# A change to a kernel

A Trainium2 kernel in Tile. Each change is traced through the code before it is run; then its result is given, and at the end why.

## The inputs

From the reference program:

~~~python
D_MODEL = 2048
BATCH = 1
SEQ = 256
DEPTH = 1
A_HEADS = 8
A_HEAD_DIM = 128
A_WIDTH = A_HEADS * A_HEAD_DIM
MOBA_BLOCK = 256
MOBA_TOPK = 3
MOBA_Q_CHUNK = 16
ROPE_THETA = 500000.0
ROPE_DIM = A_HEAD_DIM // 4
R_HEADS = 8
R_KEY_DIM = 128
R_VAL_DIM = 128
R_KWIDTH = R_HEADS * R_KEY_DIM
R_VWIDTH = R_HEADS * R_VAL_DIM
R_CHUNK = 64
N_BRANCH = 2
D_FF = 4 * D_MODEL
D_IN = 3 * A_WIDTH + 2 * R_KWIDTH + 2 * R_VWIDTH + N_BRANCH * D_MODEL
EPS = 1e-6
kernel_name = "hybrid_moba_hgrn2_gated_merge_block"
_drawn_inputs = setup_inputs
def setup_inputs(seed: int = 0) -> dict:
    key = jax.random.key(seed)
    ks = jax.random.split(key, 16)
    f32 = jnp.float32
    def nrm(k, shape, fan_in):
        return jax.random.normal(k, shape, f32) * (fan_in ** -0.5)
    def gain(k, shape):
        return 1.0 + 0.02 * jax.random.normal(k, shape, f32)
    return {
        "x": jax.random.normal(ks[0], (BATCH, SEQ, D_MODEL), f32),
        "w_in": nrm(ks[1], (DEPTH, D_MODEL, D_IN), D_MODEL),
        "b_gate": 0.02 * jax.random.normal(ks[2], (DEPTH, N_BRANCH, D_MODEL), f32),
        "attn_norm_g": gain(ks[3], (DEPTH, D_MODEL)),
        "q_norm_g": gain(ks[4], (DEPTH, A_HEAD_DIM)),
        "k_norm_g": gain(ks[5], (DEPTH, A_HEAD_DIM)),
        "hgrn_lb_logits": 0.5 * jax.random.normal(ks[6], (DEPTH + 1, R_KWIDTH), f32),
        "hgrn_out_norm_g": gain(ks[7], (DEPTH, R_VAL_DIM)),
        "w_up_a": nrm(ks[8], (DEPTH, A_WIDTH, D_MODEL), A_WIDTH),
        "w_up_r": nrm(ks[9], (DEPTH, R_VWIDTH, D_MODEL), R_VWIDTH),
        "w_out": nrm(ks[10], (DEPTH, D_MODEL, D_MODEL), D_MODEL),
        "mlp_norm_g": gain(ks[11], (DEPTH, D_MODEL)),
        "w_mlp1": nrm(ks[12], (DEPTH, D_MODEL, D_FF), D_MODEL),
        "w_mlp2": nrm(ks[13], (DEPTH, D_FF, D_MODEL), D_FF),
    }
def setup_inputs(seed=0):
    import zlib
    import numpy as np
    out = dict(_drawn_inputs(seed))
    spreads = {}
    factors = {'b_gate': 8.0,
     'attn_norm_g': 7.369,
     'q_norm_g': 8.0,
     'k_norm_g': 8.0,
     'hgrn_lb_logits': 2.976,
     'hgrn_out_norm_g': 31.956,
     'mlp_norm_g': 9.127}
    for name, (base, spread) in spreads.items():
        noise = np.random.default_rng([zlib.crc32(name.encode()), seed]).standard_normal(out[name].shape)
        drawn = base * np.exp(spread * noise) if base else spread * noise
        out[name] = jnp.asarray(drawn.astype(out[name].dtype))
    for name, factor in factors.items():
        out[name] = (out[name] * factor).astype(out[name].dtype)
    return out
~~~

## The kernel

This version passes the check below.

~~~python
from contextlib import ExitStack
import numpy as np
import concourse.bass as bass
import concourse.tile as tile
from concourse import mybir
from concourse._compat import with_exitstack
F32 = mybir.dt.float32
F32R = mybir.dt.float32r
I32 = mybir.dt.int32
AF = mybir.ActivationFunctionType
OP = mybir.AluOpType
AX = mybir.AxisListType
P = 128
T = 256
D = 2048
KD = D // P
NH = 8
FF = 8192
EPS = 1e-6
NEG = -1e30
UW = 2048
LEVELS = 8
WARM = 8
@with_exitstack
def layer_kernel(ctx: ExitStack, tc: tile.TileContext, xT, vecs, wv, wm, wg, wu, wo, w1, w2, cf, cm, out):
    nc = tc.nc
    cp = ctx.enter_context(tc.tile_pool(name="const", bufs=1))
    wp = ctx.enter_context(tc.tile_pool(name="weights", bufs=3))
    dp = ctx.enter_context(tc.tile_pool(name="spill", bufs=1, space=bass.MemoryType.DRAM))
    catp = ctx.enter_context(tc.tile_pool(name="cat", bufs=1))
    early = ExitStack()
    pool = {
        "g": early.enter_context(tc.tile_pool(name="gen", bufs=20)),
        "s": early.enter_context(tc.tile_pool(name="small", bufs=3)),
        "m": early.enter_context(tc.tile_pool(name="pmain", bufs=4, space=bass.MemoryType.PSUM)),
        "p": early.enter_context(tc.tile_pool(name="pside", bufs=4, space=bass.MemoryType.PSUM)),
    }
    cnt = [0]
    def uid(s):
        cnt[0] += 1
        return f"{s}_{cnt[0]}"
    def g4(s, shape=(P, 1024), dt=F32):
        return pool["g"].tile(list(shape), dt, tag="g", name=uid(s))
    def s1(s, dt=F32, n=256):
        return pool["s"].tile([P, n], dt, tag=f"s{n}", name=uid(s), bufs=6 if n == 256 else 3)
    def bank(s, where="p"):
        return pool[where].tile([P, 512], F32, tag="b", name=uid(s))
    units = []
    for u in range(16):
        units.append(wv[u])
    for u in range(40):
        units.append(wm[u])
    for u in range(16):
        units.append(wg[u])
    for u in range(16):
        units += [wm[40 + u], wu[u]]
    for u in range(16):
        units.append(wo[u])
    MLP = len(units)
    def rows(k, b):
        half, s, q = k // 8, k // 4 % 2, k % 4
        at = 32 * half + 8 * b
        w = w2[at : at + 8].rearrange("(u s) p f -> s p u f", s=2)[s]
        return w[:, :, q * 512 : (q + 1) * 512]
    split = {}
    raws = {}
    def pieces(u):
        n = 4 if u < 2 else 2 if u < 6 else 1
        w = UW // n
        return [slice(i * w, (i + 1) * w) for i in range(n)]
    def load(u):
        if u >= len(units) or u in raws:
            return
        raws[u] = wp.tile([P, UW], F32, tag="raw", name=f"raw{u}")
        for s in pieces(u):
            if u < 4:
                load_x(u, s)
            nc.sync.dma_start(raws[u][:, s], units[u][:, s])
    xr = []
    def load_x(c, s):
        if s.start == 0:
            xr.append(g4("xr", (P, 4, T)))
        if s.start % 1024 == 0:
            k = slice(s.start // 512, s.start // 512 + 2)
            nc.sync.dma_start(xr[c][:, k, :], xT[c][:, k, :])
    def two_parts(u):
        return [wp.tile([P, UW], F32R, tag=n, name=f"{n}{u}") for n in ("hi", "lo")]
    def cut(u):
        if u >= len(units):
            return
        raw = raws.pop(u)
        hi, lo = two_parts(u)
        for s in pieces(u):
            if u < 4:
                parts_of_x(range(4 * u + s.start // 512, 4 * u + s.stop // 512))
            nc.scalar.activation(hi[:, s], raw[:, s], AF.Copy)
            nc.vector.tensor_sub(lo[:, s], raw[:, s], hi[:, s].bitcast(F32))
        split[u] = (hi, lo)
    AHEAD = 2
    done = [0]
    later = []
    def ahead(u):
        if u < MLP:
            load(u)
            cut(u)
        elif u - MLP < len(later):
            split[u] = later[u - MLP][0]()
    def unit():
        u = done[0]
        done[0] += 1
        ahead(u + AHEAD)
        return split.pop(u)
    side = []
    budget = [0.0]
    def step(allow=2.8):
        budget[0] = min(allow, budget[0] + allow)
        for s in list(side[:2]):
            if budget[0] <= 0:
                break
            c = next(s, None)
            if c is None:
                side.remove(s)
            else:
                budget[0] -= c
    def drain():
        while side:
            for s in list(side):
                if next(s, None) is None:
                    side.remove(s)
    NV = 16 + 16 + 32 + 3 + 16
    vt = cp.tile([P, NV], F32, name="vt")
    nc.scalar.dma_start(vt, vecs)
    warm = pool["g"].tile([P, 512], F32R, tag="g", name="warm")
    nc.vector.memset(warm.bitcast(F32), 0.0)
    pwarm = bank("pwarm")
    for i in range(WARM):
        nc.tensor.matmul(pwarm, warm[:, :P], warm, start=True, stop=True)
    first = cp.tile([P, 1], F32, name="first")
    nc.scalar.activation(first, warm[:, :1].bitcast(F32), AF.Copy)
    for u in range(3):
        load(u)
    ident = cp.tile([P, P], F32, name="ident")
    ahead_consts = pool["s"].tile([P, 768], F32, name="consts", bufs=1)
    cmask = ahead_consts[:, :256]
    rope = ahead_consts[:32, 256:768]
    eye32 = cp.tile([P, 32], I32, name="eye32")
    left = cp.tile([P, 5, 16], I32, name="left")
    def load_consts():
        nc.sync.dma_start(ident, cf[:, :128])
        nc.sync.dma_start(cmask, cf[:, 128:384])
        nc.sync.dma_start(rope, cf[:32, 384:896])
        for b in range(4):
            r = slice(32 * b, 32 * b + 32)
            nc.sync.dma_start(eye32[r], cm[r, 32 * b : 32 * b + 32])
            m = cm[r, 128:].rearrange("p (v c) -> p v c", v=5)
            nc.sync.dma_start(left[r], m[:, :, 16 * b : 16 * b + 16])
    g_in = vt[:, 0:16]
    g_mlp = vt[:, 16:32]
    b_gate = vt[:, 32:64].rearrange("p (a k) -> p a k", a=2)
    g_q, g_k, g_o = (vt[:, 64 + i : 65 + i] for i in range(3))
    lbl = vt[:, 67:83].rearrange("p (a h) -> p a h", a=2)
    ones_r = cp.tile([P, P], F32R, name="ones_r")
    nc.vector.memset(ones_r.bitcast(F32), 1.0)
    ones = cp.tile([P, P], F32, name="ones")
    nc.vector.memset(ones, 1.0)
    eps_t = cp.tile([P, 1], F32, name="eps_t")
    nc.vector.memset(eps_t, EPS)
    lsc_t = cp.tile([P, 1], F32, name="lsc_t")
    nc.vector.memset(lsc_t, float(-0.5 * np.log(128.0)))
    xcat = catp.tile([P, KD, 512], F32R, tag="cat", name="xcat")
    def parts_of_x(ks):
        for k in ks:
            src = xr[k // 4][:, k % 4, :]
            nc.scalar.activation(xcat[:, k, :T], src, AF.Copy, scale=g_in[:, k : k + 1])
            nc.vector.scalar_tensor_tensor(
                xcat[:, k, T:], src, g_in[:, k : k + 1], xcat[:, k, :T].bitcast(F32), op0=OP.mult, op1=OP.subtract
            )
    for u in range(2):
        cut(u)
    def rms_rows(ps, dst, n):
        nc.scalar.activation(dst, ps, AF.Sqrt, scale=1.0 / n, bias=eps_t)
        nc.vector.reciprocal(dst, dst)
    rstd = cp.tile([P, T], F32, name="rstd")
    rcol = cp.tile([P, 2], F32, name="rcol")
    lb = cp.tile([P, 2, NH], F32, name="lb")
    def prepare():
        acc = g4("acc", (P, 4, T))
        for c in range(4):
            if c == 0:
                nc.scalar.activation(acc, xr[0], AF.Square)
            else:
                sq = g4("xsq", (P, 4, T))
                nc.scalar.activation(sq, xr[c], AF.Square)
                nc.vector.tensor_add(acc, acc, sq)
            if c % 2:
                yield 1.2 * c
        ssum = s1("ssum")
        nc.vector.tensor_reduce(ssum, acc.rearrange("p k t -> p t k"), axis=AX.X, op=OP.add)
        yield 1.2
        ps = bank("ps_ss")
        for t in range(2):
            nc.tensor.matmul(ps[:, t : t + 1], ssum[:, t * P : (t + 1) * P], ones[:, :1], start=True, stop=True)
        rms_rows(ps[:, :2], rcol, D)
        ps = bank("ps_ss")
        nc.tensor.matmul(ps[:, :T], ones, ssum, start=True, stop=True)
        rms_rows(ps[:, :T], rstd, D)
        yield 2.2
        lbm = cp.tile([P, NH], F32, name="lbm")
        lbe = cp.tile([P, 2, NH], F32, name="lbe")
        nc.vector.tensor_max(lbm, lbl[:, 0, :], lbl[:, 1, :])
        for i in range(2):
            nc.vector.tensor_sub(lbe[:, i, :], lbl[:, i, :], lbm)
        nc.scalar.activation(lbe, lbe, AF.Exp)
        nc.vector.tensor_add(lbm, lbe[:, 0, :], lbe[:, 1, :])
        nc.vector.reciprocal(lbm, lbm)
        nc.vector.tensor_mul(lb[:, 0, :], lbe[:, 0, :], lbm)
        nc.vector.tensor_scalar(lb[:, 1, :], lb[:, 0, :], -1.0, 1.0, op0=OP.mult, op1=OP.add)
        yield 1.0
    vv, ii = [[g4(n, (P, 1024)) for _ in range(2)] for n in ("v", "i")]
    def leave(c, pst):
        for t in range(2):
            dst = (vv if c < 2 else ii)[t][:, (c % 2) * 512 : (c % 2 + 1) * 512]
            nc.scalar.activation(dst, pst[t], AF.Copy, scale=rcol[:, t : t + 1])
    full = []
    for c in range(4):
        pst = [bank(f"pv{t}", "m") for t in range(2)]
        for q in range(4):
            hi, lo = unit()
            hi, lo = (x.rearrange("p (k f) -> p k f", k=4) for x in (hi, lo))
            for k in range(4):
                kk = 4 * q + k
                for t in range(2):
                    xh = xcat[:, kk, t * P : (t + 1) * P]
                    xl = xcat[:, kk, T + t * P : T + (t + 1) * P]
                    nc.tensor.matmul(pst[t], xh, hi[:, k, :], start=(kk == 0), stop=False)
                    nc.tensor.matmul(pst[t], xh, lo[:, k, :], start=False, stop=False)
                    nc.tensor.matmul(pst[t], xl, hi[:, k, :], start=False, stop=(kk == KD - 1))
            if c == 0 and q == 3:
                load_consts()
                side.append(prepare())
            step(3.6)
            if q == 3 and full:
                leave(*full.pop())
        full.append((c, pst))
    leave(*full.pop())
    def ws(parts, pst=None):
        pst = pst if pst is not None else bank("pw", "m")
        n = len(parts)
        for i, (h, l, cat) in enumerate(parts):
            nc.tensor.matmul(pst, h, cat, start=(i == 0), stop=False)
        for i, (h, l, cat) in enumerate(parts):
            nc.tensor.matmul(pst[:, T:], l, cat[:, :T], start=False, stop=(i == n - 1))
        return pst
    def unit_parts(hi, lo, cats, off=0):
        return [
            (hi[:, off + k * P : off + (k + 1) * P], lo[:, off + k * P : off + (k + 1) * P], c)
            for k, c in enumerate(cats)
        ]
    def summed(pst, dst):
        c = s1("cross")
        nc.scalar.activation(c, pst[:, T:], AF.Copy)
        nc.vector.tensor_add(dst, pst[:, :T], c)
    xcats = [xcat[:, k, :] for k in range(KD)]
    def project(dst):
        pst = ws(unit_parts(*unit(), xcats))
        s = s1("s")
        summed(pst, s)
        nc.vector.tensor_mul(dst, s, rstd)
    def to_parts(dst, src, lo_engine=None):
        nc.scalar.activation(dst[0], src, AF.Copy)
        nc.vector.tensor_sub(dst[1], src, dst[0].bitcast(F32))
    orc = [None] * NH
    oac = [None] * NH
    ro = [None] * 2
    def recur(g, q, f):
        sg = g4("rsg", (P, 4, T))
        nc.scalar.activation(sg, q, AF.Sigmoid)
        nc.scalar.activation(f, f, AF.Sigmoid)
        nc.vector.tensor_mul(q, q, sg)
        yield 1.2
        for h in range(4):
            hh = 4 * g + h
            nc.vector.tensor_scalar(
                f[:, h, :], f[:, h, :], lb[:, 1, hh : hh + 1], lb[:, 0, hh : hh + 1], op0=OP.mult, op1=OP.add
            )
        ks = g4("rks", (P, 4, T))
        nc.vector.tensor_scalar(ks, f, -1.0, 1.0, op0=OP.mult, op1=OP.add)
        sd = g4("rsd", (P, 8, P))
        nc.gpsimd.memset(sd, 0.0)
        near = s1("near").rearrange("p (i t) -> p i t", i=8)
        nc.gpsimd.memset(near, 0.0)
        yield 1.5
        pd = bank("pd")
        for h in range(4):
            for t in range(2):
                for b in range(4):
                    c = slice(t * P + 32 * b, t * P + 32 * b + 32)
                    i = 2 * h + t
                    nc.tensor.matmul(
                        pd[32 * b : 32 * b + 32, i * 32 : (i + 1) * 32], ks[:, h, c], q[:, h, c], start=True, stop=True
                    )
        nc.vector.copy_predicated(
            near,
            eye32[:, None, :].to_broadcast([P, 8, 32]),
            pd[:, :256].rearrange("p (i t) -> p i t", i=8),
        )
        qp = g4("rqp", (P, 4, T))
        nc.vector.tensor_mul(qp, q, f)
        yield 2.3
        sx = g4("rsx", (P, 4, P))
        tot = f.rearrange("p h t -> p (h t)")
        for lv in range(LEVELS):
            h2 = 1 << lv
            nb = P // (2 * h2)
            pd = bank("pd")
            if lv < 7:
                for h in range(4):
                    for t in range(2):
                        i = 2 * h + t
                        if lv < 5:
                            for b in range(4):
                                c = slice(t * P + 32 * b, t * P + 32 * b + 32)
                                rhs = qp[:, h, c].rearrange("p (n a j) -> p n a j", a=2, j=h2)[:, :, 1, :]
                                dst = pd[32 * b : 32 * b + 32, i * 16 : (i + 1) * 16]
                                nc.tensor.matmul(
                                    dst.rearrange("p (n j) -> p n j", j=h2), ks[:, h, c], rhs, start=True, stop=True
                                )
                            continue
                        for n in range(nb):
                            at = n * 2 * h2
                            c = t * P + at
                            nc.tensor.matmul(
                                pd[at : at + h2, i * h2 : (i + 1) * h2],
                                ks[:, h, c : c + h2], qp[:, h, c + h2 : c + 2 * h2], start=True, stop=True,
                            )
                if lv < 5:
                    mk = left[:, lv, :].rearrange("p (n j) -> p n j", j=h2)
                    dst = near.rearrange("p i (n a j) -> p i n a j", a=2, j=h2)[:, :, :, 1, :]
                    nc.vector.copy_predicated(
                        dst,
                        mk[:, None, :, :].to_broadcast([P, 8, 16 // h2, h2]),
                        pd[:, :128].rearrange("p (i n j) -> p i n j", i=8, j=h2),
                    )
                    if lv == 4:
                        for b in range(4):
                            r = slice(32 * b, 32 * b + 32)
                            nc.scalar.activation(sd[r, :, r], near[r], AF.Copy)
                else:
                    for n in range(nb):
                        at = n * 2 * h2
                        nc.scalar.activation(
                            sd[at : at + h2, :, at + h2 : at + 2 * h2],
                            pd[at : at + h2, : 8 * h2].rearrange("p (i j) -> p i j", i=8), AF.Copy,
                        )
                kv = ks.rearrange("p h (n a j) -> p (h n) a j", a=2, j=h2)
                qv = qp.rearrange("p h (n a j) -> p (h n) a j", a=2, j=h2)
                tv = tot.rearrange("p (n a) -> p n a", a=2)
                n = kv.shape[1]
                nc.vector.tensor_mul(kv[:, :, 0, :], kv[:, :, 0, :], tv[:, :, 1:2].to_broadcast([P, n, h2]))
                nc.vector.tensor_mul(qv[:, :, 1, :], qv[:, :, 1, :], tv[:, :, 0:1].to_broadcast([P, n, h2]))
                nt = pool["s"].tile([P, n], F32, tag="tot" if n > 256 else "tots", name=uid("tot"), bufs=2)
                nc.vector.tensor_mul(nt, tv[:, :, 0], tv[:, :, 1])
                tot = nt
                yield 2.2
            else:
                for h in range(4):
                    nc.tensor.matmul(
                        pd[:, h * P : (h + 1) * P], ks[:, h, :P], qp[:, h, P:], start=True, stop=True
                    )
                nc.scalar.activation(sx, pd.rearrange("p (h t) -> p h t", h=4), AF.Copy)
                yield 0.1
        o = g4("ro", (P, 4, T))
        for b in range(2):
            po = bank("po")
            for j in range(2):
                h = 2 * b + j
                hc = slice((4 * g + h) * P, (4 * g + h + 1) * P)
                nc.tensor.matmul(po[:, j * T : j * T + P], ii[0][:, hc], sd[:, 2 * h, :], start=True, stop=True)
                nc.tensor.matmul(po[:, j * T + P : (j + 1) * T], ii[0][:, hc], sx[:, h, :], start=True, stop=False)
                nc.tensor.matmul(
                    po[:, j * T + P : (j + 1) * T], ii[1][:, hc], sd[:, 2 * h + 1, :], start=False, stop=True
                )
            nc.scalar.activation(o[:, 2 * b : 2 * b + 2, :], po.rearrange("p (h t) -> p h t", h=2), AF.Copy)
        ro[g] = o
        yield 0.1
    def head_rms(x, log_scale=0.0):
        sq = g4("sq", (P, 4, T))
        nc.scalar.activation(sq, x, AF.Square)
        yield 0.1
        sh = g4("sqh", (P, 4, T), F32R)
        nc.scalar.activation(sh, sq, AF.Copy)
        sl = g4("sql", (P, 4, T), F32R)
        nc.vector.tensor_sub(sl, sq, sh.bitcast(F32))
        yield 1.2
        for b in range(2):
            pb = bank("pb")
            hs = slice(2 * b, 2 * b + 2)
            nc.tensor.matmul(pb, ones_r, sh[:, hs, :], start=True, stop=False)
            nc.tensor.matmul(pb, ones_r, sl[:, hs, :], start=False, stop=True)
            nc.scalar.activation(
                sq[:, hs, :], pb.rearrange("p (h t) -> p h t", h=2), AF.Ln, scale=1.0 / P, bias=eps_t
            )
        nc.scalar.activation(sq, sq, AF.Exp, scale=-0.5, bias=log_scale)
        yield 0.1
        return sq
    def recur_out(g, sg):
        o = ro[g]
        rs = yield from head_rms(o)
        nc.vector.scalar_tensor_tensor(o, o, g_o, rs, op0=OP.mult, op1=OP.mult)
        nc.vector.tensor_mul(o, o, sg)
        yield 2.3
        for b in range(2):
            oc = g4("orc", (P, 2, 512), F32R)
            to_parts((oc[:, :, :T], oc[:, :, T:]), o[:, 2 * b : 2 * b + 2, :])
            for j in range(2):
                orc[4 * g + 2 * b + j] = oc[:, j, :]
        yield 1.2
    shuf = [(i + 16) % 32 for i in range(32)]
    def rotate(x):
        r = pool["g"].tile([32, 4, T], F32, tag="g", name=uid("rot"))
        nc.vector.stream_shuffle(r, x[:32], shuf)
        nc.vector.tensor_mul(x[:32], x[:32], rope[:, None, :T].to_broadcast([32, 4, T]))
        yield 2.3
        nc.vector.tensor_mul(r, r, rope[:, None, T:].to_broadcast([32, 4, T]))
        nc.vector.tensor_add(x[:32], x[:32], r)
        yield 2.3
    def attend(g, q, k):
        rq = yield from head_rms(q, lsc_t)
        nc.vector.scalar_tensor_tensor(q, q, g_q, rq, op0=OP.mult, op1=OP.mult)
        yield 1.2
        yield from rotate(q)
        rk = yield from head_rms(k)
        nc.vector.scalar_tensor_tensor(k, k, g_k, rk, op0=OP.mult, op1=OP.mult)
        yield 1.2
        yield from rotate(k)
        nmx = pool["s"].tile([P, 8], F32, tag="c8", name=uid("nmx"), bufs=8)
        sm = pool["s"].tile([P, 8], F32, tag="c8", name=uid("sm"), bufs=8)
        pt = []
        l0 = g4("l0", (P, 4, P))
        l1 = g4("l1", (P, 4, T))
        for t, l in ((0, l0), (1, l1)):
            w = (t + 1) * P
            mk = cmask[:, T - w :]
            per = 512 // w
            for b in range(4 // per):
                pl = bank("pl")
                for j in range(per):
                    h = b * per + j
                    nc.tensor.matmul(
                        pl[:, j * w : (j + 1) * w], q[:, h, t * P : (t + 1) * P], k[:, h, :w], start=True, stop=True
                    )
                nc.vector.tensor_add(
                    l[:, b * per : (b + 1) * per, :],
                    pl.rearrange("p (h s) -> p h s", h=per),
                    mk[:, None, :].to_broadcast([P, per, w]),
                )
            c = slice(4 * t, 4 * t + 4)
            nc.vector.tensor_reduce(nmx[:, c], l, axis=AX.X, op=OP.max, negate=True)
            for h in range(4):
                i = 4 * t + h
                nc.scalar.activation(
                    l[:, h, :], l[:, h, :], AF.Exp, bias=nmx[:, i : i + 1], accum_out=sm[:, i : i + 1]
                )
            yield 1.5 * (t + 1)
            nc.vector.reciprocal(sm[:, c], sm[:, c])
            nc.vector.tensor_mul(l, l, sm[:, c][:, :, None].to_broadcast([P, 4, w]))
            yield 0.6 * (t + 1) + 0.2
            for s in range(t + 1):
                ptr = bank("ptr")
                for h in range(4):
                    nc.tensor.transpose(ptr[:, h * P : (h + 1) * P], l[:, h, s * P : (s + 1) * P], ident)
                d = g4("pt", (P, 4, P))
                nc.scalar.activation(d, ptr.rearrange("p (h t) -> p h t", h=4), AF.Copy)
                pt.append(d)
            yield 0.1
        for b in range(2):
            po = bank("po")
            for j in range(2):
                h = 2 * b + j
                hc = slice((4 * g + h) * P, (4 * g + h + 1) * P)
                nc.tensor.matmul(po[:, j * T : j * T + P], vv[0][:, hc], pt[0][:, h, :], start=True, stop=True)
                nc.tensor.matmul(po[:, j * T + P : (j + 1) * T], vv[0][:, hc], pt[1][:, h, :], start=True, stop=False)
                nc.tensor.matmul(po[:, j * T + P : (j + 1) * T], vv[1][:, hc], pt[2][:, h, :], start=False, stop=True)
            oc = g4("oac", (P, 2, 512), F32R)
            to_parts((oc[:, :, :T], oc[:, :, T:]), po.rearrange("p (h t) -> p h t", h=2))
            for j in range(2):
                oac[4 * g + 2 * b + j] = oc[:, j, :]
        yield 1.2
    for g in range(2):
        q = g4("rq", (P, 4, T))
        f = g4("rf", (P, 4, T))
        for d in (q, f):
            for h in range(4):
                project(d[:, h, :])
                step()
        side.append(recur(g, q, f))
    for g in range(2):
        sg = g4("sgr", (P, 4, T))
        for h in range(4):
            project(sg[:, h, :])
            step()
        nc.scalar.activation(sg, sg, AF.Sigmoid)
        side.append(recur_out(g, sg))
    for g in range(2):
        q = g4("aq", (P, 4, T))
        k = g4("ak", (P, 4, T))
        for d in (q, k):
            for h in range(4):
                project(d[:, h, :])
                step()
        side.append(attend(g, q, k))
    ga = []
    for j in range(KD):
        if j % 4 == 0:
            gt = g4("ga", (P, 4, T))
        project(gt[:, j % 4, :])
        ga.append(gt[:, j % 4, :])
        step()
    drain()
    mcat = []
    for j in range(KD):
        gr = s1("gr")
        project(gr)
        sig = nc.scalar.activation(gr, gr, AF.Sigmoid, bias=b_gate[:, 1, j : j + 1])
        with tc.issue_after(sig.ins):
            nc.scalar.activation(ga[j], ga[j], AF.Sigmoid, bias=b_gate[:, 0, j : j + 1])
        hi, lo = unit()
        pr = ws(unit_parts(hi, lo, orc, 1024))
        pa = ws(unit_parts(hi, lo, oac, 0))
        r = s1("r")
        summed(pr, r)
        nc.vector.tensor_mul(r, r, gr)
        a = s1("a")
        summed(pa, a)
        nc.vector.tensor_mul(a, a, ga[j])
        nc.vector.tensor_add(a, a, r)
        if j % 2 == 0:
            mt = g4("mcat", (P, 2, 512), F32R)
        to_parts((mt[:, j % 2, :T], mt[:, j % 2, T:]), a)
        mcat.append(mt[:, j % 2, :])
    x2cats = []
    EIGHTHS = 8
    LAST = EIGHTHS - 1
    ucat = {}
    usum = {}
    upart = {}
    pairs = {}
    sums = [[dp.tile([P, 512], F32, name=f"sum{h}{i}") for i in range(7)] for h in range(2)]
    def raw_of(name, src):
        if name[0] == "w":
            r = wp.tile([P, UW], F32, tag="raw", name=uid(name))
        else:
            r = pool["s"].tile([P, UW], F32, tag="raw2", name=uid(name), bufs=2)
        if len(src.shape) == 2:
            nc.sync.dma_start(r, src)
        else:
            nc.sync.dma_start(r.rearrange("p (u f) -> p u f", u=4), src)
        return r
    def halves(r):
        hi, lo = two_parts(uid("w"))
        nc.scalar.activation(hi, r, AF.Copy)
        nc.vector.tensor_sub(lo, r, hi.bitcast(F32))
        return hi, lo
    def s2(s):
        return pool["s"].tile([P, 2, T], F32, tag="s512", name=uid(s), bufs=4)
    def norm2():
        ps2 = bank("ps_ss2", "p")
        for t in range(2):
            nc.tensor.matmul(ps2[:, t : t + 1], acc2[:, t * P : (t + 1) * P], ones[:, :1], start=True, stop=True)
        nc.vector.tensor_scalar(rcol2, ps2[:, :2], 1.0 / D, EPS, op0=OP.mult, op1=OP.add)
        nc.vector.reciprocal(rcol2, rcol2)
    def first(c, j):
        def prep():
            return halves(raw_of("w1", w1[8 * c + j]))
        def run():
            if j == 0:
                ucat[c] = []
                usum[c] = [g4("uk", (P, 4, T)) for _ in range(2)]
            if j % 2 == 0:
                pairs[c] = pool["m"].tile([P, 2, 512], F32, tag="pair", name=uid("pu"), bufs=2)
            both = pairs[c]
            ws(unit_parts(*unit(), x2cats), both[:, j % 2, :])
            if c == 0 and j == 0:
                norm2()
            if j % 2 == 0:
                return
            cross = s2("cross")
            nc.scalar.activation(cross, both[:, :, T:], AF.Copy)
            t = s2("t")
            nc.vector.tensor_add(t, both[:, :, :T], cross)
            nc.scalar.activation(t, t, AF.Relu)
            u2 = usum[c][j // 4][:, j % 4 - 1 : j % 4 + 1, :]
            nc.scalar.activation(u2, t, AF.Square)
            ut = g4("ucat", (P, 2, 512), F32R)
            ucat[c].append(ut)
            to_parts((ut[:, :, :T], ut[:, :, T:]), u2)
            if j == 7 and c < LAST:
                side_sums(c)
        return prep, run
    def side_sums(c):
        (a1, a2), H = usum.pop(c), slice(0, P)
        L = slice(P, T)
        nc.vector.tensor_add(a2[:, :, L], a1[:, :, L], a2[:, :, L])
        nc.vector.tensor_sub(a1[:, :, L], a1[:, :, H], a1[:, :, L])
        nc.vector.tensor_sub(a1[:, :, H], a2[:, :, L], a1[:, :, H])
        nc.vector.tensor_sub(a2[:, :, H], a2[:, :, H], a1[:, :, H])
        parts = []
        for a in (a2, a1):
            h, l = (g4(n, (P, 4, T), F32R) for n in ("sh", "sl"))
            to_parts((h, l), a)
            parts.append((h, l))
        upart[c] = parts[::-1]
    def of_u(c, half, t):
        r = []
        for k in range(4 * half, 4 * half + 4):
            x = ucat[c][k // 2][:, k % 2, :]
            r.append((x[:, t * P : (t + 1) * P], x[:, T + t * P : T + (t + 1) * P]))
        return r
    def of_sum(c, half, t):
        h, l = upart[c][half]
        return [(h[:, k, t * P : (t + 1) * P], l[:, k, t * P : (t + 1) * P]) for k in range(4)]
    def rows_product(pst, stat, parts, begin, end):
        hi, lo = (w.rearrange("p (u k f) -> p k u f", u=4, k=4) for w in parts)
        for k, (xh, xl) in enumerate(stat):
            nc.tensor.matmul(pst, xh, hi[:, k], start=(begin and k == 0), stop=False)
            nc.tensor.matmul(pst, xh, lo[:, k], start=False, stop=False)
            nc.tensor.matmul(pst, xl, hi[:, k], start=False, stop=(end and k == 3))
    def seven(c, h):
        w = {}
        b1, b2 = 2 * h, 2 * h + 1
        def p_b11():
            w["b11"] = raw_of("b11", rows(2 * c, b1))
            return halves(w["b11"])
        def p_t1():
            w["b12"] = raw_of("b12", rows(2 * c, b2))
            nc.vector.tensor_sub(w["b11"], w["b12"], w["b11"])
            return halves(w["b11"])
        def p_t3():
            w["b22"] = raw_of("w22", rows(2 * c + 1, b2))
            nc.vector.tensor_sub(w["b12"], w["b22"], w["b12"])
            return halves(w["b12"])
        def p_b22():
            return halves(w["b22"])
        def p_t2():
            nc.vector.tensor_sub(w["b11"], w["b22"], w["b11"])
            return halves(w["b11"])
        def p_b21():
            w["b21"] = raw_of("b21", rows(2 * c + 1, b1))
            return halves(w["b21"])
        def p_t4():
            nc.vector.tensor_sub(w["b11"], w["b11"], w["b21"])
            return halves(w["b11"])
        def product(i, stat):
            def run():
                pst = bank(f"ps{i}", "p")
                rows_product(pst, stat(), unit(), True, True)
                r = pool["s"].tile([P, 512], F32, tag="stage", name=uid("stage"), bufs=4)
                nc.scalar.activation(r, pst, AF.Copy)
                if c == 0:
                    nc.gpsimd.dma_start(sums[h][i - 1], r)
                else:
                    nc.gpsimd.dma_start(sums[h][i - 1], r, accum_op=OP.add)
            return run
        return [
            (p_b11, product(1, lambda: of_u(c, 0, 0))),
            (p_t1, product(5, lambda: of_sum(c, 1, 1))),
            (p_t3, product(7, lambda: of_sum(c, 0, 1))),
            (p_b22, product(3, lambda: of_sum(c, 1, 0))),
            (p_t2, product(6, lambda: of_sum(c, 0, 0))),
            (p_b21, product(2, lambda: of_u(c, 1, 0))),
            (p_t4, product(4, lambda: of_u(c, 1, 1))),
        ]
    blocks = [[None] * 4 for _ in range(2)]
    back = []
    totals = {}
    def fetch():
        for h in range(2):
            tiles = [g4("back") for _ in range(4)]
            totals[h] = [t[:, i : i + 512] for t in tiles for i in (0, 512)][:7]
            for i in range(7):
                nc.gpsimd.dma_start(totals[h][i], sums[h][i])
        for i in range(4):
            t = g4("x2", (P, 4, T))
            nc.gpsimd.dma_start(t, kept[i])
            back.append(t)
    def combine(h):
        r1, r2, r3, r4, r5, r6, r7 = totals[h]
        nc.vector.tensor_add(r6, r1, r6)
        nc.vector.tensor_add(r1, r1, r2)
        nc.vector.tensor_add(r3, r3, r5)
        nc.vector.tensor_add(r3, r3, r6)
        nc.vector.tensor_add(r7, r7, r6)
        nc.vector.tensor_sub(r4, r7, r4)
        nc.vector.tensor_add(r5, r7, r5)
        for t, (x, y) in enumerate(((r1, r3), (r4, r5))):
            blocks[t][2 * h], blocks[t][2 * h + 1] = x, y
    def turn(b):
        for j in range(4):
            ptr = bank("pt", "p")
            for t in range(2):
                nc.tensor.transpose(ptr[:, t * P : (t + 1) * P], blocks[t][b][:, j * P : (j + 1) * P], ident)
            d = back[b][:, j, :]
            nc.vector.tensor_add(d, ptr[:, :T], d)
            (nc.scalar if j % 2 else nc.sync).dma_start(out[4 * b + j], d)
    ends = {}
    def closing(b, h):
        def prep():
            return halves(raw_of("w2", rows(2 * LAST + h, b)))
        def run():
            if h == 0:
                if b % 2 == 0:
                    two = pool["m"].tile([P, 2, 512], F32, tag="pair", name=uid("pz"), bufs=2)
                    ends[b] = [two[:, t, :] for t in range(2)]
                else:
                    ends[b] = [bank(f"pz{t}", "p") for t in range(2)]
            parts = unit()
            for t in range(2):
                rows_product(ends[b][t], of_u(LAST, h, t), parts, h == 0, h == 1)
            if b == 0 and h == 0:
                fetch()
            if h == 1:
                if b % 2 == 0:
                    combine(b // 2)
                for t in range(2):
                    d = blocks[t][b]
                    nc.vector.tensor_add(d, ends[b][t], d)
                    nc.scalar.activation(d, d, AF.Copy, scale=rcol2[:, t : t + 1])
            elif b > 0:
                turn(b - 1)
        return prep, run
    work = [first(0, j) for j in range(8)]
    for c in range(LAST):
        f = [first(c + 1, j) for j in range(8)]
        s7 = seven(c, 0) + seven(c, 1)
        for name in "fssfssfssfssfssfsfsfss":
            work.append((f if name == "f" else s7).pop(0))
    work += [closing(b, h) for b in range(4) for h in range(2)]
    later.extend(work)
    x2 = []
    for c in range(4):
        t = g4("x2", (P, 4, T))
        nc.gpsimd.dma_start(t, xT[c])
        x2.append(t)
    x2cat = catp.tile([P, KD, 512], F32R, tag="cat", name="x2cat")
    acc2 = cp.tile([P, T], F32, name="acc2")
    for j in range(KD):
        pst = ws(unit_parts(*unit(), mcat))
        d = x2[j // 4][:, j % 4, :]
        nc.vector.tensor_add(d, pst[:, :T], d)
        nc.vector.tensor_add(d, pst[:, T:], d)
        nc.scalar.activation(x2cat[:, j, :T], d, AF.Copy, scale=g_mlp[:, j : j + 1])
        nc.vector.scalar_tensor_tensor(
            x2cat[:, j, T:], d, g_mlp[:, j : j + 1], x2cat[:, j, :T].bitcast(F32), op0=OP.mult, op1=OP.subtract
        )
        if j == 0:
            nc.scalar.activation(acc2, d, AF.Square)
        else:
            sq = s1("sq2")
            nc.scalar.activation(sq, d, AF.Square)
            nc.vector.tensor_add(acc2, acc2, sq)
    rcol2 = cp.tile([P, 2], F32, name="rcol2")
    kept = dp.tile([4, P, 4, T], F32, name="kept")
    x2cats.extend(x2cat[:, k, :] for k in range(KD))
    for c in range(4):
        nc.gpsimd.dma_start(kept[c], x2[c])
    early.close()
    pool["g"] = ctx.enter_context(tc.tile_pool(name="gen2", bufs=16))
    pool["s"] = ctx.enter_context(tc.tile_pool(name="small2", bufs=3))
    pool["m"] = ctx.enter_context(tc.tile_pool(name="ppair", bufs=2, space=bass.MemoryType.PSUM))
    pool["p"] = ctx.enter_context(tc.tile_pool(name="pone", bufs=4, space=bass.MemoryType.PSUM))
    for _, run in work:
        run()
    turn(3)
def _consts():
    pos = np.arange(T, dtype=np.float32)
    inv = np.float32(500000.0) ** (-np.arange(0, 32, 2, dtype=np.float32) / np.float32(32))
    ang = (pos[:, None] * inv[None, :].astype(np.float32)).astype(np.float32)
    cos, sin = np.cos(ang).astype(np.float32).T, np.sin(ang).astype(np.float32).T
    cf = np.zeros((P, 896), np.float32)
    cf[:, :128] = np.eye(P, dtype=np.float32)
    i = np.arange(P)
    cf[:, 256:384] = np.where(i[None, :] <= i[:, None], 0.0, NEG)
    cf[:32, 384:640] = np.concatenate([cos, cos])
    cf[:32, 640:896] = np.concatenate([-sin, sin])
    cm = np.zeros((P, 128 + 5 * 64), np.int32)
    cm[:, :128] = np.eye(P)
    for lv in range(5):
        h = 1 << lv
        for c in range(64):
            b = (c // h) * 2 * h
            cm[b : b + h, 128 + 64 * lv + c] = 1
    return cf, cm
def _ws(w):
    k, f = w.shape
    return np.ascontiguousarray(w.reshape(k // P, P, f // P, P).transpose(2, 1, 0, 3))
def kernel(**inputs):
    import concourse.bacc as bacc
    from concourse.bass_utils import run_bass_kernel_spmd
    a = {n: np.asarray(v) for n, v in inputs.items()}
    w_in = a["w_in"][0]
    cols = {}
    at = 0
    for n, w in zip(("qa", "ka", "va", "qr", "fr", "ir", "gr", "ga", "gb"), [1024] * 7 + [2048] * 2):
        cols[n] = w_in[:, at : at + w]
        at += w
    wv = np.concatenate([cols["va"], cols["ir"]], axis=1)
    wv = wv.reshape(4, 4, P, 4, 512).transpose(3, 0, 2, 1, 4).reshape(16, P, UW)
    tiles = {n: _ws(cols[n]).reshape(-1, P, UW) for n in ("qa", "ka", "qr", "fr", "gr", "ga", "gb")}
    wm = np.concatenate(
        [tiles[n][4 * g : 4 * g + 4] for g in range(2) for n in ("qr", "fr")]
        + [tiles["gr"]]
        + [tiles[n][4 * g : 4 * g + 4] for g in range(2) for n in ("qa", "ka")]
        + [tiles["gb"]]
    )
    wu = np.stack([_ws(a["w_up_a"][0]), _ws(a["w_up_r"][0])], axis=2).reshape(16, P, UW)
    wo = _ws(a["w_out"][0]).reshape(16, P, UW)
    w1 = _ws(a["w_mlp1"][0]).reshape(64, P, UW)
    w2 = _ws(a["w_mlp2"][0]).reshape(16, P, 4, UW)
    w2 = np.ascontiguousarray(w2.reshape(16, P, 2, 2, UW).transpose(2, 0, 3, 1, 4)).reshape(64, P, UW)
    vecs = np.concatenate(
        [
            a["attn_norm_g"].reshape(16, P).T,
            a["mlp_norm_g"].reshape(16, P).T,
            a["b_gate"].reshape(32, P).T,
            a["q_norm_g"].reshape(P, 1),
            a["k_norm_g"].reshape(P, 1),
            a["hgrn_out_norm_g"].reshape(P, 1),
            a["hgrn_lb_logits"].reshape(16, P).T,
        ],
        axis=1,
    )
    xT = a["x"][0].T.reshape(4, 4, P, T).transpose(0, 2, 1, 3)
    cf, cm = _consts()
    arrays = {
        "xT": xT, "vecs": vecs, "wv": wv, "wm": wm, "wg": tiles["ga"], "wu": wu, "wo": wo,
        "w1": w1, "w2": w2, "cf": cf, "cm": cm,
    }
    arrays = {n: np.ascontiguousarray(v) for n, v in arrays.items()}
    nc = bacc.Bacc("TRN2", target_bir_lowering=False, num_devices=1)
    args = [
        nc.dram_tensor(n, v.shape, mybir.dt.from_np(v.dtype), kind="ExternalInput").ap() for n, v in arrays.items()
    ]
    out = nc.dram_tensor("out", (16, P, T), F32, kind="ExternalOutput").ap()
    with tile.TileContext(nc) as tc:
        layer_kernel(tc, *args, out)
    r = run_bass_kernel_spmd(nc, [arrays], core_ids=[0])
    got = np.asarray(r.results[0]["out"])
    return np.ascontiguousarray(got.reshape(D, T).T)[None]
~~~

## The check

Each version is built for the chip and then run in the instruction-level simulator with its race detector on. The run must end, and the outputs must be finite and agree with the reference within bounds. A version can fail by a data race, a semaphore race, a deadlock, NaN or inf, wrong values, a read of memory that it has not written, or a refusal by the build. The simulator fills memory that was never written with NaN and refuses most reads of bytes that still belong to an earlier tile. Tile gives a tile its slot at its first write; tiles of one tag take their slots in the order in which the code first writes them, while other ready work may be reordered; a deadlock over slots is found when the kernel is built. The race detector takes semaphore waits and drains, with what follows from them, as order. Queue order serves between TensorE's matmuls and transposes, except in the row-tile case below; on another engine it does not order a compute instruction's write after an earlier compute instruction's read, whatever the distance. It also counts as data races, when nothing orders them, two engines on one PSUM bank and 32-partition quadrant, reads included; two matmuls from different row tiles of one tiling mode into one bank and quadrant; and two Pool instructions in which different Q7 cores both read or both write the same 16 partitions, the cores being counted from each operand's start partition. A wait on an engine's compute instruction covers its earlier compute instructions. Most reads of SBUF or PSUM bytes last written under another tensor's name are refused, padding included.

## Change 1, to the kernel above

~~~diff
--- before.py
+++ after.py
@@ -32,9 +32,9 @@
     pool = {
         "g": early.enter_context(tc.tile_pool(name="gen", bufs=20)),
         "s": early.enter_context(tc.tile_pool(name="small", bufs=3)),
-        "m": early.enter_context(tc.tile_pool(name="pmain", bufs=4, space=bass.MemoryType.PSUM)),
-        "p": early.enter_context(tc.tile_pool(name="pside", bufs=4, space=bass.MemoryType.PSUM)),
     }
+    pm = ctx.enter_context(tc.tile_pool(name="pmain", bufs=2, space=bass.MemoryType.PSUM))
+    pp = ctx.enter_context(tc.tile_pool(name="pside", bufs=4, space=bass.MemoryType.PSUM))
     cnt = [0]
     def uid(s):
         cnt[0] += 1
@@ -43,8 +43,16 @@
         return pool["g"].tile(list(shape), dt, tag="g", name=uid(s))
     def s1(s, dt=F32, n=256):
         return pool["s"].tile([P, n], dt, tag=f"s{n}", name=uid(s), bufs=6 if n == 256 else 3)
-    def bank(s, where="p"):
-        return pool[where].tile([P, 512], F32, tag="b", name=uid(s))
+    def bank(s):
+        return pp.tile([P, 512], F32, tag="b", name=uid(s))
+    def two_banks(s):
+        return pm.tile([P, 2, 512], F32, tag="pair", name=uid(s))
+    half = []
+    def main_bank(s):
+        if not half:
+            two = two_banks(s)
+            half.extend((two[:, 1, :], two[:, 0, :]))
+        return half.pop()
     units = []
     for u in range(16):
         units.append(wv[u])
@@ -99,16 +107,21 @@
     AHEAD = 2
     done = [0]
     later = []
-    def ahead(u):
-        if u < MLP:
-            load(u)
-            cut(u)
-        elif u - MLP < len(later):
-            split[u] = later[u - MLP][0]()
+    def stage_of(m, name):
+        if 0 <= m < len(later) and name in later[m]:
+            return later[m][name]()
     def unit():
         u = done[0]
         done[0] += 1
-        ahead(u + AHEAD)
+        m = u - MLP
+        stage_of(m + 3, "add")
+        if u + AHEAD < MLP:
+            load(u + AHEAD)
+            cut(u + AHEAD)
+        else:
+            split[u + AHEAD] = stage_of(m + 2, "split")
+        stage_of(m + 5, "load5")
+        stage_of(m + 4, "load")
         return split.pop(u)
     side = []
     budget = [0.0]
@@ -223,7 +236,7 @@
             nc.scalar.activation(dst, pst[t], AF.Copy, scale=rcol[:, t : t + 1])
     full = []
     for c in range(4):
-        pst = [bank(f"pv{t}", "m") for t in range(2)]
+        pst = [main_bank("pv") for t in range(2)]
         for q in range(4):
             hi, lo = unit()
             hi, lo = (x.rearrange("p (k f) -> p k f", k=4) for x in (hi, lo))
@@ -244,7 +257,7 @@
         full.append((c, pst))
     leave(*full.pop())
     def ws(parts, pst=None):
-        pst = pst if pst is not None else bank("pw", "m")
+        pst = pst if pst is not None else main_bank("pw")
         n = len(parts)
         for i, (h, l, cat) in enumerate(parts):
             nc.tensor.matmul(pst, h, cat, start=(i == 0), stop=False)
@@ -545,7 +558,7 @@
     usum = {}
     upart = {}
     pairs = {}
-    sums = [[dp.tile([P, 512], F32, name=f"sum{h}{i}") for i in range(7)] for h in range(2)]
+    sums = [dp.tile([P, 7, 512], F32, name=f"sum{h}") for h in range(2)]
     def raw_of(name, src):
         if name[0] == "w":
             r = wp.tile([P, UW], F32, tag="raw", name=uid(name))
@@ -564,26 +577,28 @@
     def s2(s):
         return pool["s"].tile([P, 2, T], F32, tag="s512", name=uid(s), bufs=4)
     def norm2():
-        ps2 = bank("ps_ss2", "p")
+        ps2 = bank("ps_ss2")
         for t in range(2):
             nc.tensor.matmul(ps2[:, t : t + 1], acc2[:, t * P : (t + 1) * P], ones[:, :1], start=True, stop=True)
         nc.vector.tensor_scalar(rcol2, ps2[:, :2], 1.0 / D, EPS, op0=OP.mult, op1=OP.add)
         nc.vector.reciprocal(rcol2, rcol2)
     def first(c, j):
-        def prep():
-            return halves(raw_of("w1", w1[8 * c + j]))
+        w = {}
+        def load():
+            w["w"] = raw_of("w1", w1[8 * c + j])
         def run():
             if j == 0:
                 ucat[c] = []
                 usum[c] = [g4("uk", (P, 4, T)) for _ in range(2)]
             if j % 2 == 0:
-                pairs[c] = pool["m"].tile([P, 2, 512], F32, tag="pair", name=uid("pu"), bufs=2)
-            both = pairs[c]
-            ws(unit_parts(*unit(), x2cats), both[:, j % 2, :])
+                pairs[c] = two_banks("pu")
+            ws(unit_parts(*unit(), x2cats), pairs[c][:, j % 2, :])
+        def post():
             if c == 0 and j == 0:
                 norm2()
             if j % 2 == 0:
                 return
+            both = pairs[c]
             cross = s2("cross")
             nc.scalar.activation(cross, both[:, :, T:], AF.Copy)
             t = s2("t")
@@ -596,7 +611,7 @@
             to_parts((ut[:, :, :T], ut[:, :, T:]), u2)
             if j == 7 and c < LAST:
                 side_sums(c)
-        return prep, run
+        return {"load": load, "split": lambda: halves(w["w"]), "run": run, "post": post}
     def side_sums(c):
         (a1, a2), H = usum.pop(c), slice(0, P)
         L = slice(P, T)
@@ -628,60 +643,50 @@
     def seven(c, h):
         w = {}
         b1, b2 = 2 * h, 2 * h + 1
-        def p_b11():
-            w["b11"] = raw_of("b11", rows(2 * c, b1))
-            return halves(w["b11"])
-        def p_t1():
-            w["b12"] = raw_of("b12", rows(2 * c, b2))
-            nc.vector.tensor_sub(w["b11"], w["b12"], w["b11"])
-            return halves(w["b11"])
-        def p_t3():
-            w["b22"] = raw_of("w22", rows(2 * c + 1, b2))
-            nc.vector.tensor_sub(w["b12"], w["b22"], w["b12"])
-            return halves(w["b12"])
-        def p_b22():
-            return halves(w["b22"])
-        def p_t2():
-            nc.vector.tensor_sub(w["b11"], w["b22"], w["b11"])
-            return halves(w["b11"])
-        def p_b21():
-            w["b21"] = raw_of("b21", rows(2 * c + 1, b1))
-            return halves(w["b21"])
-        def p_t4():
-            nc.vector.tensor_sub(w["b11"], w["b11"], w["b21"])
-            return halves(w["b11"])
-        def product(i, stat):
+        def l(name, half, b):
+            def load():
+                w[name] = raw_of(name, rows(2 * c + half, b))
+            return load
+        def less(dst, x, y):
+            def add():
+                nc.vector.tensor_sub(w[dst], w[x], w[y])
+            return add
+        def product(i, stat, of, **stages):
+            at = {}
             def run():
-                pst = bank(f"ps{i}", "p")
-                rows_product(pst, stat(), unit(), True, True)
+                at["p"] = bank(f"ps{i}")
+                rows_product(at["p"], stat(), unit(), True, True)
+            def post():
                 r = pool["s"].tile([P, 512], F32, tag="stage", name=uid("stage"), bufs=4)
-                nc.scalar.activation(r, pst, AF.Copy)
+                nc.scalar.activation(r, at["p"], AF.Copy)
                 if c == 0:
-                    nc.gpsimd.dma_start(sums[h][i - 1], r)
+                    nc.gpsimd.dma_start(sums[h][:, i - 1, :], r)
                 else:
-                    nc.gpsimd.dma_start(sums[h][i - 1], r, accum_op=OP.add)
-            return run
+                    nc.gpsimd.dma_start(sums[h][:, i - 1, :], r, accum_op=OP.add)
+            return {"split": lambda: halves(w[of]), "run": run, "post": post, **stages}
         return [
-            (p_b11, product(1, lambda: of_u(c, 0, 0))),
-            (p_t1, product(5, lambda: of_sum(c, 1, 1))),
-            (p_t3, product(7, lambda: of_sum(c, 0, 1))),
-            (p_b22, product(3, lambda: of_sum(c, 1, 0))),
-            (p_t2, product(6, lambda: of_sum(c, 0, 0))),
-            (p_b21, product(2, lambda: of_u(c, 1, 0))),
-            (p_t4, product(4, lambda: of_u(c, 1, 1))),
+            product(1, lambda: of_u(c, 0, 0), "b11", load=l("b11", 0, b1)),
+            product(3, lambda: of_sum(c, 1, 0), "w22", load=l("w22", 1, b2)),
+            product(5, lambda: of_sum(c, 1, 1), "b11", load5=l("b12", 0, b2), add=less("b11", "b12", "b11")),
+            product(7, lambda: of_sum(c, 0, 1), "b12", add=less("b12", "w22", "b12")),
+            product(6, lambda: of_sum(c, 0, 0), "w22", add=less("w22", "w22", "b11")),
+            product(2, lambda: of_u(c, 1, 0), "b21", load=l("b21", 1, b1)),
+            product(4, lambda: of_u(c, 1, 1), "b21", add=less("b21", "w22", "b21")),
         ]
     blocks = [[None] * 4 for _ in range(2)]
     back = []
     totals = {}
     def fetch():
         for h in range(2):
-            tiles = [g4("back") for _ in range(4)]
-            totals[h] = [t[:, i : i + 512] for t in tiles for i in (0, 512)][:7]
-            for i in range(7):
-                nc.gpsimd.dma_start(totals[h][i], sums[h][i])
+            totals[h] = []
+            for i in range(0, 7, 2):
+                n = min(2, 7 - i)
+                t = g4("back")
+                nc.gpsimd.dma_start(t[:, : n * 512].rearrange("p (i f) -> p i f", i=n), sums[h][:, i : i + n, :])
+                totals[h] += [t[:, k * 512 : (k + 1) * 512] for k in range(n)]
         for i in range(4):
             t = g4("x2", (P, 4, T))
-            nc.gpsimd.dma_start(t, kept[i])
+            nc.sync.dma_start(t, kept[i])
             back.append(t)
     def combine(h):
         r1, r2, r3, r4, r5, r6, r7 = totals[h]
@@ -696,7 +701,7 @@
             blocks[t][2 * h], blocks[t][2 * h + 1] = x, y
     def turn(b):
         for j in range(4):
-            ptr = bank("pt", "p")
+            ptr = bank("pt")
             for t in range(2):
                 nc.tensor.transpose(ptr[:, t * P : (t + 1) * P], blocks[t][b][:, j * P : (j + 1) * P], ident)
             d = back[b][:, j, :]
@@ -704,18 +709,22 @@
             (nc.scalar if j % 2 else nc.sync).dma_start(out[4 * b + j], d)
     ends = {}
     def closing(b, h):
-        def prep():
-            return halves(raw_of("w2", rows(2 * LAST + h, b)))
+        w = {}
+        def load():
+            w["w"] = raw_of("w2", rows(2 * LAST + h, b))
         def run():
             if h == 0:
                 if b % 2 == 0:
-                    two = pool["m"].tile([P, 2, 512], F32, tag="pair", name=uid("pz"), bufs=2)
+                    two = two_banks("pz")
                     ends[b] = [two[:, t, :] for t in range(2)]
                 else:
-                    ends[b] = [bank(f"pz{t}", "p") for t in range(2)]
+                    ends[b] = [bank(f"pz{t}") for t in range(2)]
             parts = unit()
             for t in range(2):
                 rows_product(ends[b][t], of_u(LAST, h, t), parts, h == 0, h == 1)
+            if (b, h) in turns:
+                turn(turns[b, h])
+        def post():
             if b == 0 and h == 0:
                 fetch()
             if h == 1:
@@ -725,14 +734,13 @@
                     d = blocks[t][b]
                     nc.vector.tensor_add(d, ends[b][t], d)
                     nc.scalar.activation(d, d, AF.Copy, scale=rcol2[:, t : t + 1])
-            elif b > 0:
-                turn(b - 1)
-        return prep, run
+        return {"load": load, "split": lambda: halves(w["w"]), "run": run, "post": post}
+    turns = {(2, 0): 0, (2, 1): 1, (3, 1): 2}
     work = [first(0, j) for j in range(8)]
     for c in range(LAST):
         f = [first(c + 1, j) for j in range(8)]
         s7 = seven(c, 0) + seven(c, 1)
-        for name in "fssfssfssfssfssfsfsfss":
+        for name in "fssfssfssfs" * 2:
             work.append((f if name == "f" else s7).pop(0))
     work += [closing(b, h) for b in range(4) for h in range(2)]
     later.extend(work)
@@ -766,10 +774,13 @@
     early.close()
     pool["g"] = ctx.enter_context(tc.tile_pool(name="gen2", bufs=16))
     pool["s"] = ctx.enter_context(tc.tile_pool(name="small2", bufs=3))
-    pool["m"] = ctx.enter_context(tc.tile_pool(name="ppair", bufs=2, space=bass.MemoryType.PSUM))
-    pool["p"] = ctx.enter_context(tc.tile_pool(name="pone", bufs=4, space=bass.MemoryType.PSUM))
-    for _, run in work:
-        run()
+    post = None
+    for item in work:
+        item["run"]()
+        if post:
+            post()
+        post = item["post"]
+    post()
     turn(3)
 def _consts():
     pos = np.arange(T, dtype=np.float32)
~~~

### Trace

1. The hunks, in order.
 - Pools: the PSUM pools leave `early`. `pmain` becomes 2 slots of two banks (tag `pair`) and `pside` 4 slots of one bank (tag `b`).
 - `bank`, `two_banks`, `main_bank`: a pair is handed out as half 0, then half 1.
 - `unit`: `ahead` becomes the stages add (m+3), split (m+2), load5 (m+5) and load (m+4).
 - V loop and `ws`: they take `main_bank`.
 - `sums`: one DRAM tile `[P, 7, 512]` per h.
 - `norm2`: bank argument dropped.
 - `first`: split into `load`, `split`, `run`, `post`, with the pair shared through `pairs[c]`.
 - `seven`: products reordered, stages separated, `b11`, `w22`, `b12` and `b21` updated in place.
 - `fetch`: DMAs of two sums each; `kept` is read on the sync queue.
 - `closing` and `turns`: turn moved into `run`, sums into `post`.
 - `work`: pattern `"fssfssfssfs" * 2`.
 - Final loop: each item's `run` comes before the previous item's `post`.

2. PSUM space. `pmain` takes 2 x 2 banks and `pside` takes 4, so 8 of the 8 banks per partition that the Trainium skill's PSUM page gives. `[P, 2, 512]` fp32 puts each half in its own 2 KiB bank, so a `start=True` in one half does not clear the other's bits. `early.close()` now closes two SBUF pools while later-opened PSUM pools stay open. Those are different memories; how the builder checks pool order is not printed.

3. `main_bank` over the early phases. Calls: V 8, recur projections 16, `sgr` 8, attention 16, `ga` 16, merge 3 x 16 = 48, output 16. The sum is 128, even, so `half` is empty when `first` begins. V: c=2 needs c=0's pair, and `leave` of c=0 is written in c=1 at q=3. Merge: pair 0 is (project 0, pr 0), pair 1 is (pa 0, project 1), pair 2 is (pr 1, pa 1). Pair 2's first write follows every read of pair 0. No slot cycle there.

4. Stage indices at the border. `MLP` = 16+40+16+32+16 = 120. At u=116, m=-4, work[0] is loaded; at u=118, m=-2, it is split; at u=120 it is popped. Each item calls `unit()` once, so numbering matches `work`. Items 0 to 8 are all `first`, so no `raw2` load is requested from the old small pool.

5. Raw slots of `seven`. Positions in a group: f 0, s1 1, s2 2, f 3, s3 4, s4 5, f 6, s5 7, s6 8, f 9, s7 10. By time m:
 - `b11` is loaded at -3, split -1, becomes b12-b11 at 1, split 2, last read 4.
 - `b12` is loaded at -1, becomes w22-b12 at 2, split 3.
 - `b21` is loaded at 4, split 6, becomes w22-b21 at 7, split 8.
 - `w22` is loaded at -2, split 0, becomes w22-b11 at 4, split 5, last read 7.

 At most two `raw2` tiles are live at once. The `raw` tag holds `w22` plus at most one f weight. The values equal the old T1, T3, T2 and T4, with the same statics.

6. When do product operands exist? For c=0, work[7] is first(0,7) and work[8] is first(1,0). `side_sums(0)` runs in the post after work[8]'s run, and product 1 is work[9]. For later c, the group ends `f s`, so the post of first(c+1,7) follows the last product of c. Tag `g` then holds ucat 4 + upart 4 + ucat 4 + usum 2 = 14 of 16, and the four new tiles follow the last reads of upart[c].

7. `pairs[c]` under the delayed post. The question is which tile `both = pairs[c]` names when `post` is called. The loop is:
 `item["run"]()` / `if post: post()` / `post = item["post"]`.
 First trips, with work[0..7] = first(0,0..7):
 - run(0): `pairs[0] = two_banks("pu")`, call it A; `ws` fills A half 0.
 - run(1): `ws` fills A half 1; then post(0) calls `norm2` and returns at `if j % 2 == 0`.
 - run(2): j is even, so `pairs[c] = two_banks("pu")` rebinds `pairs[0]` to B; `ws` fills B half 0.
 - post(1): `both = pairs[c]` looks up `pairs[0]` now, and gets B, not A.

 So `nc.scalar.activation(cross, both[:, :, T:], AF.Copy)` reads B over both halves. B half 1 is first written in run(3), which is later in the code. At the read, those 256 columns of B's second bank have never been written under B's name. They hold what the slot's previous tile, a pair of the output loop, left.

8. Could a line close this? Nothing captures the tile at run time: `both` is assigned inside `post`, and the old code's assignment, made inside the same `run`, is removed. A semaphore cannot help, because the run(3) writes come after the read in program order and Tile keeps them as write-after-read. The same occurs for post(3), reading the pair of j=4, and post(5), reading that of j=6. post(7) is right, since the next item is first(1,0), which binds `pairs[1]`. For c at least 1 every `f` is followed by an `s`, so the post precedes the next rebinding. The fault is confined to c=0, but certain on every schedule.

9. The rest, briefly. Product posts read `at["p"]`, a dict per product, so they see their own bank. `fetch` runs after closing(0,1)'s run; the last accumulate into `sums` is coded one post earlier. `g` then holds 4 + 8 + 4 = 16 of 16. `turn(0)` in closing(2,0) follows post(0,1), `turn(1)` in (2,1) follows post(1,1), and `turn(2)` in (3,1) follows post(2,1). Two `pside` banks remain for the transposes while `ends[1]` holds two. The DRAM dependencies through `sums` and `kept` are Tile's.

10. Weighing. Pool order is only an unseen risk. Step 7's fault is definite: the ScalarE copy in post(1) reads a PSUM bank of a new pair before any write to it. The simulator refuses bytes that belong to an earlier tile, so this should stop the run before the wrong sums reach an output. No wait cycle arises from it. The forecast is a read of unwritten or stale memory, at the first `cross` copy of c=0.

Verdict before the run: it reads memory that it has not written, or goes out of bounds (chance of passing: 3 in 100).

### Result

The version read memory that it had not written, or went out of bounds.

~~~text
RuntimeError: Attempt to read data for psum tensor pu_482_6496 (id: 120) accessed memory that's potentially conflicting with
  - pw_469_6313 (line 49, id: 117)
~~~

## Trying a fix

Step 7 found this: `pu_482_6496` (id 120) is its tile B, and `pw_469_6313` (id 117, allocated at line 49) is the output-loop tile whose bytes the unwritten half still holds. Each item must keep its own pair at `run`, as product posts do; nothing else looks up `pairs` late.

~~~diff
--- before.py
+++ after.py
@@ -593,5 +593,6 @@
             if j % 2 == 0:
                 pairs[c] = two_banks("pu")
-            ws(unit_parts(*unit(), x2cats), pairs[c][:, j % 2, :])
+            w["both"] = pairs[c]
+            ws(unit_parts(*unit(), x2cats), w["both"][:, j % 2, :])
         def post():
             if c == 0 and j == 0:
@@ -599,5 +600,5 @@
             if j % 2 == 0:
                 return
-            both = pairs[c]
+            both = w["both"]
             cross = s2("cross")
             nc.scalar.activation(cross, both[:, :, T:], AF.Copy)
~~~

Items 2i and 2i+1 still share one pair, and the odd item's post now reads that pair after both halves are written. At c=0 two pairs are live at once, which `pmain` holds: the third is first written in run(4), after post(1) in the code. No tile is added. What remains is a hidden fault in the reordered products, the 16 `g` tiles at `fetch`, or the transposes sharing `pside` with `ends[1]`; the counts favour a pass. Chance of passing: 88 in 100.

The patched version passed the check.

The pass bears out that looking the pair up in `post`, after the next item had rebound `pairs[0]`, was the fault the check found; the patched version was not run on a chip. The patch cures it: post(1), post(3) and post(5) now read their own pairs, with no wait or tile added and the delayed posts kept. The risks named in the forecast did not show. The change's other hunks were not tested alone.

## Why change 1 failed

The deciding rule, a refusal of reads of bytes that still belong to an earlier tile, is the check's; the late lookup that breaks it is in the code. The kernel before the change had `both = pairs[c]` too, but in the same `run` as the last matmul, before any rebinding.

On a chip. The kernel would carry j=2's result (half 0) and stale values (half 1) through the Relu and Square into `usum` and `ucat`: wrong values (not run).

The trace in hindsight. Step 7 decided it, by calling the posts by hand, and step 8 rightly confined the fault to c=0. Recounts hold: 128 main-bank calls, `MLP` 120, the `raw2` lifetimes, 14 of 16 then 16 of 16 `g` slots. Step 1's "DMAs of two sums each" is loose, since the fourth DMA of each `h` carries one of the seven sums. The doubt in step 2 about PSUM pools outliving `early` is settled: the build went through and the simulator ran. Step 9's tail was not reached in the failing run; the patched version, which has the same lines there, passed.

To carry over. When a read of a tile is moved into a callback that runs after the next item, check whether it looks the tile up through a dict or variable that the next item rebinds, above all where consecutive items share the key.
